# A change to a kernel

A Trainium2 kernel in raw Bass for eight cores. Each change is traced through the code before it is run; then its result is given, and at the end why.

## The inputs

From the reference program:

~~~python
D_MODEL = 2048
BATCH = 4
SEQ = 2048
DEPTH = 1
DEC_BATCH = 128
DEC_SEQ = 8
PAST_LEN = 16384
CHUNK = 128
A_GROUPS = 4
A_GROUP_DIM = 256
A_WIDTH = A_GROUPS * A_GROUP_DIM
R_HEADS = 8
R_QK_DIM = 128
R_V_DIM = 256
R_QK_WIDTH = R_HEADS * R_QK_DIM
R_V_WIDTH = R_HEADS * R_V_DIM
R_CHUNK = 128
N_MEM = 256
M_HEADS = 4
M_HEAD_DIM = 256
M_WIDTH = M_HEADS * M_HEAD_DIM
N_BRANCH = 3
D_FF = -(-8 * D_MODEL // (3 * 256)) * 256
ALPHA = (2.0 * DEPTH) ** 0.25
BETA = (8.0 * DEPTH) ** -0.25
ROPE_BASE = 10000.0
LN_EPS = 1e-5
OFF_AU = N_BRANCH * D_MODEL
OFF_AV = OFF_AU + A_WIDTH
OFF_RQ = OFF_AV + A_WIDTH
OFF_RK = OFF_RQ + R_QK_WIDTH
OFF_RV = OFF_RK + R_QK_WIDTH
OFF_RG = OFF_RV + R_V_WIDTH
OFF_MQ = OFF_RG + R_V_WIDTH
IN_WIDTH = OFF_MQ + M_WIDTH
def setup_inputs(seed: int = 0) -> dict:
    key = jax.random.key(seed)
    ks = jax.random.split(key, 32)
    f32 = jnp.float32
    def nrm(k, shape, scale):
        return jax.random.normal(k, shape, f32) * scale
    L = DEPTH
    return {
        'x_prompt': nrm(ks[0], (BATCH, SEQ, D_MODEL), 1.0),
        'x_sample': nrm(ks[1], (DEC_BATCH, DEC_SEQ, D_MODEL), 1.0),
        'mem_prompt': nrm(ks[2], (BATCH, N_MEM, D_MODEL), 1.0),
        'state_ret': nrm(ks[3], (L, DEC_BATCH, R_HEADS, R_QK_DIM, R_V_DIM), 0.1),
        'cache_mem_k': nrm(ks[4], (L, DEC_BATCH, N_MEM, M_HEADS, M_HEAD_DIM), 1.0),
        'cache_mem_v': nrm(ks[5], (L, DEC_BATCH, N_MEM, M_HEADS, M_HEAD_DIM), 1.0),
        'w_in': nrm(ks[6], (L, D_MODEL, IN_WIDTH), D_MODEL ** -0.5),
        'sgu_ln_g': 1.0 + nrm(ks[7], (L, A_GROUPS, A_GROUP_DIM), 0.02),
        'sgu_ln_b': nrm(ks[8], (L, A_GROUPS, A_GROUP_DIM), 0.02),
        'sgu_w': nrm(ks[9], (L, A_GROUPS, CHUNK, CHUNK), CHUNK ** -0.5),
        'sgu_b': 1.0 + nrm(ks[10], (L, A_GROUPS, CHUNK), 0.02),
        'w_proj_a': nrm(ks[11], (L, A_WIDTH, D_MODEL), BETA * A_WIDTH ** -0.5),
        'ret_gn_g': 1.0 + nrm(ks[12], (L, R_V_WIDTH), 0.02),
        'w_proj_b': nrm(ks[13], (L, R_V_WIDTH, D_MODEL), BETA * R_V_WIDTH ** -0.5),
        'w_mem_k': nrm(ks[14], (L, D_MODEL, M_WIDTH), D_MODEL ** -0.5),
        'w_mem_v': nrm(ks[15], (L, D_MODEL, M_WIDTH), D_MODEL ** -0.5),
        'w_proj_c': nrm(ks[16], (L, M_WIDTH, D_MODEL), BETA * M_WIDTH ** -0.5),
        'w_out': nrm(ks[17], (L, D_MODEL, D_MODEL), BETA * D_MODEL ** -0.5),
        'ln1_g': 1.0 + nrm(ks[18], (L, D_MODEL), 0.02),
        'ln1_b': nrm(ks[19], (L, D_MODEL), 0.02),
        'w_ffn_gate': nrm(ks[20], (L, D_MODEL, D_FF), D_MODEL ** -0.5),
        'w_ffn_up': nrm(ks[21], (L, D_MODEL, D_FF), D_MODEL ** -0.5),
        'w_ffn_down': nrm(ks[22], (L, D_FF, D_MODEL), BETA * D_FF ** -0.5),
        'ln2_g': 1.0 + nrm(ks[23], (L, D_MODEL), 0.02),
        'ln2_b': nrm(ks[24], (L, D_MODEL), 0.02),
    }
~~~

## The kernel

This version passes the check below. Parts that the changes do not touch are left out, as marked.

~~~python
import contextlib
import math
import numpy as np
import concourse.bass as bass
import concourse.mybir as mybir
from concourse.bass_utils import run_bass_kernel_spmd
F32 = mybir.dt.float32
BF16 = mybir.dt.bfloat16
AF = mybir.ActivationFunctionType
ALU = mybir.AluOpType
AX = mybir.AxisListType
D = 2048
NPRE = 8
NOWN = 8
NT = NOWN + 1
NTOK = NT * 128
OFF_AU = 3 * D
OFF_AV = OFF_AU + 1024
OFF_RQ = OFF_AV + 1024
OFF_RK = OFF_RQ + 1024
OFF_RV = OFF_RK + 1024
OFF_RG = OFF_RV + 2048
OFF_MQ = OFF_RG + 2048
IN_W = OFF_MQ + 1024
D_FF = 5632
ALPHA = 2.0 ** 0.25
EPS = 1e-5
ARENA_WORDS = 53200
TG = [(0, 512), (512, 512), (1024, 128)]
class Signal:
    def __init__(self, sem, counts, by):
        self.sem, self.counts, self.by, self.n = sem, counts, by, 0
    def __call__(self, *key):
        self.n += self.by
        self.counts[key] = self.n
        return self.sem, self.by
    def __getitem__(self, key):
        return self.sem, self.counts.get(key if isinstance(key, tuple) else (key,), self.by)
    def now(self):
        return self.sem, self.n
class Banks:
    def __init__(self, tiles, ids, where, held):
        self.tiles, self.ids, self.where, self.held, self.i = tiles, ids, where, held, 0
    def take(self, t, what, key, freed):
        b = self.ids[self.i % len(self.ids)]
        self.i += 1
        if b in self.held:
            signal, at = self.held[b]
            t.wait_ge(*signal[at])
        self.held[b] = freed
        self.where[(what,) + key] = b
        return self.tiles[b]
def build_program(counts, where):
    nc = bass.Bass("TRN2", target_bir_lowering=False)
    def din(name, shape):
        return nc.dram_tensor(name, list(shape), F32, kind="ExternalInput").ap()
    def dout(name, shape):
        return nc.dram_tensor(name, list(shape), F32, kind="ExternalOutput").ap()
# ... lines 59 to 72 left out
    w_out = din("w_out", [4, 128, 16, 512])
# ... lines 74 to 79 left out
    vec_ln = din("vec_ln", [1, 4 * 2048])
# ... lines 81 to 89 left out
    def xrows(i):
        return x_own[i * 128:(i + 1) * 128, :] if i < NOWN else x_smp[:, :]
    def yrows(i):
        return y_own[i * 128:(i + 1) * 128, :] if i < NOWN else y_smp[:, :]
    with contextlib.ExitStack() as es:
        arena = es.enter_context(nc.sbuf_tensor("arena", [128, ARENA_WORDS], F32))[:, :]
        ps = [es.enter_context(nc.psum_tensor("ps%d" % i, [128, 512], F32))[:, :] for i in range(8)]
        held = {}
        def sig(name, by=1):
            return Signal(es.enter_context(nc.semaphore(name)), counts.setdefault(name, {}), by)
        def landing(name, n=1):
            return [sig("%s_in%d" % (name, i), 16) for i in range(n)]
        def banks(ids):
            return Banks(ps, ids, where, held)
        def bank(what, *key):
            return ps[where.get((what,) + key, 0)]
        def f32(a, n):
            return arena[:, a:a + n]
        def bf(a, n):
            return arena[:, a:a + n].bitcast(BF16)
# ... lines 110 to 112 left out
        ident, maskT_p, maskT_s = cb[:, 0:128], cb[:, 128:256], cb[:, 256:384]
# ... lines 114 to 119 left out
        CFP = f32(R0 + 8192, 2048).rearrange("p (w t d) -> p w t d", w=2, t=8)
# ... lines 121 to 126 left out
        CFO = f32(R0, 2304).rearrange("p (w t d) -> p w t d", w=2, t=9)
# ... lines 128 to 130 left out
        at = [R0 + 6400]
        def place(n):
            at[0] += n
            return at[0] - n
# ... lines 135 to 152 left out
        WV = bf(24304, 8192).rearrange("p (k n) -> p k n", k=16)
        LNA = f32(32496, 2048)
        BSB = f32(34544, 1024).rearrange("p (w g i) -> p w g i", w=2, g=4)
        WSF = f32(35568, 1024).rearrange("p (w g i) -> p w g i", w=2, g=4)
        WSB = bf(36592, 512).rearrange("p (w g i) -> p w g i", w=2, g=4)
# ... lines 158 to 176 left out
        pT = [bf(37136 + i * 128, 128).rearrange("p (t n) -> p t n", t=2) for i in range(4)]
        kin = [bf(37648 + i * 1024, 1024) for i in range(8)]
        kTb = [x.rearrange("p (k m) -> p k m", k=8) for x in kin]
        vin = [x.rearrange("p (t f) -> p t f", t=2) for x in kin]
        qmb = [bf(47888 + i * 512, 512).rearrange("p (k n) -> p k n", k=8) for i in range(2)]
        mT = bf(28912, 9216).rearrange("p (k n) -> p k n", k=16)
        NSLOT = 14
        slots = [bf(38128 + i * 512, 512).rearrange("p (k n) -> p k n", k=8) for i in range(NSLOT)]
        sgm = [f32(45296 + i * 512, 512) for i in range(3)]
        accm = [f32(46832 + i * 512, 512) for i in range(2)]
        R = [f32(X0 + i * 2048, 2048) for i in range(NT)]
        LNT = f32(19696, 4096)
        WO = [bf(a, 4096).rearrange("p (k n) -> p k n", k=16) for a in (38128, 42224, 46320, 23792)]
        xres = [f32(50416 + i * 512, 512) for i in range(3)]
        lst = [f32(51952 + i * 32, 32) for i in range(2)]
        x1b = [bf(27888, 1024), bf(52016, 1024)]
        GC = 4
        NG = 44 // GC
        hT = [bf(23792 + i * 2304, 2304).rearrange("p (k n) -> p k n", k=GC) for i in range(2)]
        wgu = [bf(38128 + i * 1024, 1024).rearrange("p (k n) -> p k n", k=16) for i in range(6)]
        wd = [bf(44272 + i * 1024, 1024).rearrange("p (k n) -> p k n", k=GC) for i in range(4)]
        sgt = [f32(48368 + i * 512, 512) for i in range(3)]
# ... lines 199 to 215 left out
        c_pe, c_act, c_dve = sig("c_pe"), sig("c_act"), sig("c_dve")
        kin_in = landing("kin", 8)
        slot_in = landing("slot", NSLOT)
        vstep = sig("dve_step")
        m_pe, m_act, m_dve = sig("m_pe"), sig("m_act"), sig("m_dve")
        ln_in, wo_in, xres_in = sig("ln_in", 16), landing("wo", 4), landing("xres", 3)
        o_pe, o_act, o_dve, o_pool, y_out = sig("o_pe"), sig("o_act"), sig("o_dve"), sig("o_pool"), sig("y_out", 16)
        wgu_in, wd_in = landing("wgu", 6), landing("wd", 4)
        f_pe, f_act, f_dve = sig("f_pe"), sig("f_act"), sig("f_dve")
        block = es.enter_context(nc.Block())
        b_items = [(h, i) for h in range(8) for i in range(NT)]
        def head_at(step):
            return step // NT if step % NT == 3 and step // NT < 8 else None
        def item(step, lag):
            return b_items[step - lag] if 0 <= step - lag < len(b_items) else None
        def nth(h, i):
            return h * NT + i
        def decay(h, n):
            return math.exp(n * math.log1p(-(2.0 ** (-5.0 - h))))
        def by_act(h, i):
            return nth(h, i) % 2 == 0
        m_groups = (("g0", (4, 5)), ("a", (0,)), ("g1", (6, 7)), ("b", (1, 2)), ("g2", (8, 9)), ("c", (3,)))
        def pe_use(h, i):
            return ds_mm[h, 7] if i == NOWN else dT_mm[h, i]
        def o_of_cast(c):
            return o_mm[c // 8, c % 8]
        def pe_program(t):
            held.clear()
            ring = banks(range(8))
            def over(p, gi):
                return p[:, 0:TG[gi][1]].rearrange("p (i n) -> p i n", n=128)
            def toks(src, k, gi):
                o, n = TG[gi]
                return src[:, o // 128:(o + n) // 128, k, :] if src is xT else src[:, k, o:o + n]
# ... lines 250 to 393 left out
            def turn_p(ring_, i, hh):
                t.wait_ge(*c_dve["p", i, hh])
                p = ring_.take(t, "pT", (i, hh), (c_dve if hh % 2 else c_act, ("pT", i, hh))).bitcast(BF16)
                t.transpose(p[:, 0:128], pbf[hh][:, 0:128], ident)
                t.transpose(p[:, 128:256], pbf[hh][:, 128:256], ident).then_inc(*c_pe("pT", i, hh))
            for step in range(len(c_items) + 2):
# ... lines 400 to 408 left out
                if step >= 2:
# ... lines 410 to 412 left out
                    for q in range(2):
                        for mt in range(2):
                            x = t.matmul(p[:, q * 128:(q + 1) * 128], vp[:, mt, (2 * hh + q) * 128:(2 * hh + q + 1) * 128],
                                         pT[hh][:, mt, :], start=mt == 0, stop=mt == 1)
                    x.then_inc(*c_pe("c", i, hh))
            acc = [banks((hh,)).take(t, "s", (8, hh), (c_act, ("ex", 8, hh))) for hh in range(4)]
            ring_k = banks((4, 5, 6, 7))
            for b in range(16):
                t.wait_ge(*kin_in[b % 8][b])
                t.wait_ge(*c_dve["qmb", b])
                for hh in range(4):
                    for q in range(2):
                        x = t.matmul(acc[hh][:, 0:256], qmb[b % 2][:, 2 * hh + q, :], kTb[b % 8][:, 2 * hh + q, :],
                                     start=b == 0 and q == 0, stop=b == 15 and q == 1)
                x.then_inc(*c_pe("sb", b))
            for hh in range(4):
                turn_p(ring_k, 8, hh)
# ... lines 430 to 432 left out
            for b in range(16):
                t.wait_ge(*kin_in[b % 8][16 + b])
                for ec in range(8):
                    for mt in range(2):
                        x = t.matmul(acc[ec // 4][:, (ec % 4) * 128 + 8 * b:(ec % 4) * 128 + 8 * b + 8],
                                     vin[b % 8][:, mt, ec * 128:(ec + 1) * 128], pT[ec // 2][:, mt, 8 * b:8 * b + 8],
                                     start=mt == 0, stop=mt == 1)
                x.then_inc(*c_pe("pv", b))
            t.wait_ge(*c_act["cs", 0])
            t.wait_ge(*c_dve["cs", 1])
            for m in range(16):
                for q in range(10):
                    t.wait_ge(*slot_in[(m * 10 + q) % NSLOT][m, q])
                for gi, (o, n) in enumerate(TG):
                    for name, qs in m_groups:
                        src = {"a": aT, "b": bT, "c": cT}.get(name, xT)
                        p = ring.take(t, "m" + name, (m, gi), (m_act if name[0] == "g" else m_dve, (name, m, gi)))
                        nk = 8 * len(qs)
                        for k in range(nk):
                            w = slots[(m * 10 + qs[k // 8]) % NSLOT]
                            x = t.matmul(over(p, gi) if src is xT else p[:, 0:n], w[:, k % 8, :], toks(src, k, gi), start=k == 0, stop=k == nk - 1)
                        x.then_inc(*m_pe(name, m, gi))
            t.wait_ge(*m_dve["m", 15, 2])
            for step in range(NT + 1):
                if step < NT:
                    i = step
                    for n in range(4):
                        t.wait_ge(*wo_in[n][0])
                        p = ring.take(t, "y", (i, n), (o_dve, ("r", i, n)))
                        for k in range(16):
                            x = t.matmul(p, mT[:, k, i * 128:(i + 1) * 128], WO[n][:, k, :], start=k == 0, stop=k == 15)
                        x.then_inc(*o_pe("o", i, n))
                if step:
                    i = step - 1
                    t.wait_ge(*o_act["xb", i])
                    for hf in range(2):
                        p = ring.take(t, "x1", (i, hf), (o_dve if hf else o_act, ("x1", i))).bitcast(BF16)
                        for k in range(8):
                            kk = hf * 8 + k
                            x = t.transpose(p[:, k * 128:(k + 1) * 128], x1b[i % 2][:, kk * 128:(kk + 1) * 128], ident)
                        x.then_inc(*o_pe("xt", i, hf))
            t.wait_ge(*o_act["x1", 8])
            t.wait_ge(*o_dve["x1", 8])
            for g in range(NG):
                for cl in range(GC):
                    c = g * GC + cl
                    t.wait_ge(*wgu_in[2 * c % 6][c])
                    t.wait_ge(*wgu_in[(2 * c + 1) % 6][c])
                    for gi, (o, n) in enumerate(TG):
                        for q, name in enumerate("gu"):
                            p = ring.take(t, "f" + name, (c, gi), (f_dve, ("h", c, gi)) if q else (f_act, ("s", c, gi)))
                            for k in range(16):
                                x = t.matmul(p[:, 0:n], wgu[(2 * c + q) % 6][:, k, :], mT[:, k, o:o + n], start=k == 0, stop=k == 15)
                            x.then_inc(*f_pe(name, c, gi))
                t.wait_ge(*f_dve["h", g * GC + GC - 1, 2])
                for n in range(4):
                    t.wait_ge(*wd_in[n][g])
                order = [(n, i) for n in range(4) for i in range(NT)]
                for n, i in (order if g < NG - 1 else sorted(order, key=lambda z: z[1])):
                    p = ring.take(t, "d", (g, n, i), (f_dve, ("d", g, n, i)))
                    for k in range(GC):
                        x = t.matmul(p, hT[g % 2][:, k, i * 128:(i + 1) * 128], wd[n][:, k, :], start=k == 0, stop=k == GC - 1)
                    x.then_inc(*f_pe("d", g, n, i))
        def act_program(a):
            def copy(dst, src):
                return a.activation(dst, src, AF.Copy)
            a.wait_ge(*cs_in[0])
            for j in range(64):
                h, i = j // 8, j % 8
                a.wait_ge(*kv0_mm[h, i])
                if j >= 2:
                    a.wait_ge(*rot0[(j - 2) // 8, (j - 2) % 8])
                a.activation(kf0[j % 2], bank("kv0", h, i)[:, 0:128], AF.Copy, scale=kscale[:, h:h + 1]).then_inc(*kf0_ev(h, i))
                if j >= 3:
                    a.wait_ge(*d0_mm[(j - 3) // 8, (j - 3) % 8])
                copy(vb0[j % 3], bank("kv0", h, i)[:, 128:384]).then_inc(*vb0_ev(h, i))
            a.wait_ge(*t0_up[7, 7])
            def cast_state(h, i):
                c = h * 8 + i
                if c >= 2:
                    a.wait_ge(*o_of_cast(c - 2))
                a.activation(S_bf[c % 2], Tall[:, h, :], AF.Copy, scale=decay(h, 128)).then_inc(*S_cast(h, i))
            for step in range(len(b_items) + 4):
                h = head_at(step)
                if h is not None:
                    cast_state(h, 0)
                    for i in range(NT):
                        a.wait_ge(*g_mm[h, i])
                        if h:
                            a.wait_ge(*b_dve["bg", h - 1, i])
                        a.activation(sg_f[i], bank("g", h, i)[:, 0:256], AF.Silu).then_inc(*g_silu(h, i))
                it = item(step, 0)
                if it:
# ... lines 526 to 593 left out
            for j in range(4):
# ... lines 595 to 599 left out
                if j < 2:
                    for cc in (0, 2):
                        a.wait_ge(*c_pe["kT", j, cc])
                        copy(kTp[:, j * 4 + cc, :], bank("kT", j, cc)[:, 0:256]).then_inc(*c_act("kT", j, cc))
            for c in range(8):
                for gi, (o, n) in enumerate(TG):
                    if (c * 3 + gi) % 2 == 0:
                        a.wait_ge(*c_pe["qm", c, gi])
                        copy(qmT[:, c, o:o + n], bank("qm", c, gi)[:, 0:n]).then_inc(*c_act("qm", c, gi))
            def exp_of(i, hh):
                st = sst[:, hh, :]
                a.wait_ge(*c_dve["mx", i, hh])
                a.activation(pex[hh], bank("s", i, hh)[:, 0:256], AF.Exp, bias=st[:, 1:2], scale=1.0 / 16.0,
                             accum_out=st[:, 2:3]).then_inc(*c_act("ex", i, hh))
            def p_turned(i, hh):
                a.wait_ge(*c_pe["pT", i, hh])
                if i and i < NOWN:
                    a.wait_ge(*c_pe["c", i - 1, hh])
                copy(pT[hh], bank("pT", i, hh).bitcast(BF16)[:, 0:256].rearrange("p (t n) -> p t n", t=2)).then_inc(*c_act("pT", i, hh))
            c_items = [(i, hh) for i in range(NOWN) for hh in range(4)]
            for step in range(len(c_items) + 2):
# ... lines 621 to 624 left out
                if step >= 2 and c_items[step - 2][1] % 2 == 1:
                    i, hh = c_items[step - 2]
                    a.wait_ge(*c_pe["c", i, hh])
                    copy(cT[:, 2 * hh:2 * hh + 2, i * 128:(i + 1) * 128],
                         bank("c", i, hh)[:, 0:256].rearrange("p (j n) -> p j n", j=2)).then_inc(*c_act("c", i, hh))
            for hh in range(4):
                exp_of(8, hh)
                if hh % 2 == 0:
                    p_turned(8, hh)
            a.wait_ge(*c_pe["pv", 15])
            copy(cT[:, 0:4, 1024:1152], bank("cs", 0).rearrange("p (k n) -> p k n", k=4)).then_inc(*c_act("cs", 0))
            for m in range(16):
                for gi, (o, n) in enumerate(TG):
                    for br, name in enumerate(("g0", "g1", "g2")):
                        a.wait_ge(*m_pe[name, m, gi])
                        if m or gi:
                            a.wait_ge(*m_dve["abc"[br], m - (gi == 0), (gi - 1) % 3])
                        a.activation(sgm[br][:, 0:n], bank("m" + name, m, gi)[:, 0:n], AF.Sigmoid).then_inc(*m_act(name, m, gi))
            def norm(at):
                j = at[1]
                a.wait_ge(*o_dve[("var",) + at])
                a.activation(lst[j % 2][:, 27:28], lst[j % 2][:, 26:27], AF.Sqrt).then_inc(*o_act("sq", *at))
                a.wait_ge(*o_dve[("nb",) + at])
                a.activation(R[j], R[j], AF.Identity, bias=lst[j % 2][:, 29:30], scale=lst[j % 2][:, 28:29]).then_inc(*o_act("id", *at))
            for step in range(NT + 1):
                if step < NT:
                    i = step
                    norm(("o", i))
                    a.wait_ge(*o_pool["b", "o", i])
                    if i >= 2:
                        a.wait_ge(*o_pe["xt", i - 2, 1])
                    copy(x1b[i % 2], R[i]).then_inc(*o_act("xb", i))
                    a.activation(R[i], R[i], AF.Copy, scale=ALPHA).then_inc(*o_act("rs", i))
                if step:
                    i = step - 1
                    a.wait_ge(*o_pe["xt", i, 0])
                    copy(mT[:, 0:8, i * 128:(i + 1) * 128],
                         bank("x1", i, 0).bitcast(BF16).rearrange("p (k n) -> p k n", k=8)).then_inc(*o_act("x1", i))
            for c in range(44):
                for gi, (o, n) in enumerate(TG):
                    j = c * 3 + gi
                    a.wait_ge(*f_pe["g", c, gi])
                    if j >= 3:
                        a.wait_ge(*f_dve["h", c - 1, gi])
                    a.activation(sgt[j % 3][:, 0:n], bank("fg", c, gi)[:, 0:n], AF.Silu).then_inc(*f_act("s", c, gi))
            for i in range(NT):
                norm(("f", i))
        def dve_program(v):
            step_ = vstep
            def rotary(dst, src, nqk, cos, sin, t1, t2, signal, *key):
                cs_ = cos.to_broadcast([128, nqk, 128])
                sa = sin[:, :, 0:64].to_broadcast([128, nqk, 64])
                sb = sin[:, :, 64:128].to_broadcast([128, nqk, 64])
                v.tensor_tensor(t1, src, cs_, ALU.mult)
                v.tensor_tensor(t2[:, :, 0:64], src[:, :, 64:128], sa, ALU.mult)
                v.tensor_tensor(t2[:, :, 64:128], src[:, :, 0:64], sb, ALU.mult).then_inc(*step_())
                v.wait_ge(*step_.now())
                v.tensor_tensor(dst, t1, t2, ALU.add).then_inc(*signal(*key))
            v.memset(Tall, 0.0).then_inc(*step_())
            v.wait_ge(*step_.now())
            v.wait_ge(*cfp_in["s"])
            one = lambda x: x.rearrange("p (j d) -> p j d", j=1)
            for step in range(65):
# ... lines 688 to 696 left out
                if step:
# ... lines 698 to 701 left out
                    v.scalar_tensor_tensor(Tall[:, h, :], Tall[:, h, :], decay(h, 128), bank("d0", h, i)[:, 0:256],
                                           ALU.mult, ALU.add).then_inc(*t0_up(h, i))
            v.wait_ge(*cb_in[0])
            v.wait_ge(*vb0_ev[7, 7])
            v.wait_ge(*cfo_in["s"])
            for step in range(len(b_items) + 4):
                h = head_at(step)
                if h is not None:
                    v.wait_ge(*gng_in[h % 2][h])
                    for i in range(NT):
                        v.wait_ge(*g_silu[h, i])
                        v.tensor_tensor(sg_f[i], sg_f[i], gng[h % 2], ALU.mult).then_inc(*b_dve("sg", h, i))
                it = item(step, 0)
                if it:
# ... lines 716 to 767 left out
                    v.tensor_scalar(on_f, p, g[:, 6:7], g[:, 10:11], ALU.subtract, ALU.mult).then_inc(*b_dve("on", h, i))
# ... lines 769 to 857 left out
                        v.tensor_copy(qmT[:, c, o:o + n], bank("qm", c, gi)[:, 0:n]).then_inc(*c_dve("qm", c, gi))
            def softmax_max(i, hh):
                st = sst[:, hh, :]
                v.wait_ge(*c_pe[("sb", 15) if i == NOWN else ("s", i, hh)])
                if i:
                    v.wait_ge(*c_dve["p", i - 1, hh])
                v.reduce_max(st[:, 0:1], bank("s", i, hh)[:, 0:256], AX.X).then_inc(*step_())
                v.wait_ge(*step_.now())
                v.tensor_scalar(st[:, 1:2], st[:, 0:1], -1.0 / 16.0, None, ALU.mult)
                v.memset(st[:, 2:3], 0.0).then_inc(*c_dve("mx", i, hh))
            def softmax_p(i, hh):
                st = sst[:, hh, :]
                v.wait_ge(*c_act["ex", i, hh])
                v.reciprocal(st[:, 3:4], st[:, 2:3]).then_inc(*step_())
                v.wait_ge(*step_.now())
                if i:
                    v.wait_ge(*c_pe["pT", i - 1, hh])
                v.tensor_scalar(pbf[hh], pex[hh], st[:, 3:4], None, ALU.mult).then_inc(*c_dve("p", i, hh))
            def p_turned(i, hh):
                v.wait_ge(*c_pe["pT", i, hh])
                if i and i < NOWN:
                    v.wait_ge(*c_pe["c", i - 1, hh])
                v.tensor_copy(pT[hh], bank("pT", i, hh).bitcast(BF16)[:, 0:256].rearrange("p (t n) -> p t n", t=2)
                              ).then_inc(*c_dve("pT", i, hh))
            c_items = [(i, hh) for i in range(NOWN) for hh in range(4)]
            for step in range(len(c_items) + 2):
# ... lines 884 to 888 left out
                if step >= 2 and c_items[step - 2][1] % 2 == 0:
                    i, hh = c_items[step - 2]
                    v.wait_ge(*c_pe["c", i, hh])
                    v.tensor_copy(cT[:, 2 * hh:2 * hh + 2, i * 128:(i + 1) * 128],
                                  bank("c", i, hh)[:, 0:256].rearrange("p (j n) -> p j n", j=2)).then_inc(*c_dve("c", i, hh))
            for n in range(2):
                v.wait_ge(*mst_out[n][n + 2])
            for b in range(16):
                if b >= 2:
                    v.wait_ge(*c_pe["sb", b - 2])
                v.tensor_tensor(qmb[b % 2], qmT[:, :, 1024:1152], blockmask[:, b:b + 1, :].to_broadcast([128, 8, 128]), ALU.mult
                                ).then_inc(*c_dve("qmb", b))
            for hh in range(4):
                softmax_max(8, hh)
                softmax_p(8, hh)
                if hh % 2:
                    p_turned(8, hh)
            v.wait_ge(*c_pe["pv", 15])
            v.tensor_copy(cT[:, 4:8, 1024:1152], bank("cs", 1).rearrange("p (k n) -> p k n", k=4)).then_inc(*c_dve("cs", 1))
            v.wait_ge(*c_act["cs", 0])
            for m in range(16):
                for gi, (o, n) in enumerate(TG):
                    x0, x1 = accm[0][:, 0:n], accm[1][:, 0:n]
                    v.wait_ge(*m_act["g0", m, gi])
                    v.wait_ge(*m_pe["a", m, gi])
                    if m or gi:
                        v.wait_ge(*m_dve["m", m - (gi == 0), (gi - 1) % 3])
                    v.tensor_tensor(x0, sgm[0][:, 0:n], bank("ma", m, gi)[:, 0:n], ALU.mult).then_inc(*m_dve("a", m, gi))
                    v.wait_ge(*m_act["g1", m, gi])
                    v.wait_ge(*m_pe["b", m, gi])
                    v.tensor_tensor(x1, sgm[1][:, 0:n], bank("mb", m, gi)[:, 0:n], ALU.mult).then_inc(*m_dve("b", m, gi))
                    v.wait_ge(*m_dve["b", m, gi])
                    v.tensor_tensor(x0, x0, x1, ALU.add).then_inc(*step_())
                    v.wait_ge(*step_.now())
                    v.wait_ge(*m_act["g2", m, gi])
                    v.wait_ge(*m_pe["c", m, gi])
                    v.tensor_tensor(x1, sgm[2][:, 0:n], bank("mc", m, gi)[:, 0:n], ALU.mult).then_inc(*m_dve("c", m, gi))
                    v.wait_ge(*m_dve["c", m, gi])
                    v.tensor_tensor(mT[:, m, o:o + n], x0, x1, ALU.add).then_inc(*m_dve("m", m, gi))
            def norm(at):
                j = at[1]
                ls = lst[j % 2]
                for c in range(4):
                    y = v.bn_stats(ls[:, c * 6:(c + 1) * 6], R[j][:, c * 512:(c + 1) * 512])
                y.then_inc(*step_())
                v.wait_ge(*step_.now())
                v.bn_aggr(ls[:, 24:26], ls[:, 0:24]).then_inc(*step_())
                v.wait_ge(*step_.now())
                v.tensor_scalar(ls[:, 26:27], ls[:, 25:26], EPS, None, ALU.add).then_inc(*o_dve("var", *at))
                v.wait_ge(*o_act[("sq",) + at])
                v.reciprocal(ls[:, 28:29], ls[:, 27:28]).then_inc(*step_())
                v.wait_ge(*step_.now())
                v.scalar_tensor_tensor(ls[:, 29:30], ls[:, 24:25], -1.0, ls[:, 28:29], ALU.mult, ALU.mult).then_inc(*o_dve("nb", *at))
                v.wait_ge(*o_act[("id",) + at])
                v.wait_ge(*ln_in[at[0]])
                v.tensor_tensor(R[j], R[j], LNT[:, 0:2048], ALU.mult).then_inc(*o_dve("g", *at))
            for step in range(NT + 1):
                if step < NT:
                    i = step
                    for n in range(4):
                        x = i * 4 + n
                        v.wait_ge(*xres_in[x % 3][x])
                        v.wait_ge(*o_pe["o", i, n])
                        v.scalar_tensor_tensor(R[i][:, n * 512:(n + 1) * 512], xres[x % 3], ALPHA, bank("y", i, n),
                                               ALU.mult, ALU.add).then_inc(*o_dve("r", i, n))
                    v.wait_ge(*o_dve["r", i, 3])
                    norm(("o", i))
                if step:
                    i = step - 1
                    v.wait_ge(*o_pe["xt", i, 1])
                    v.tensor_copy(mT[:, 8:16, i * 128:(i + 1) * 128],
                                  bank("x1", i, 1).bitcast(BF16).rearrange("p (k n) -> p k n", k=8)).then_inc(*o_dve("x1", i))
            for g in range(NG):
                if g >= 2:
                    v.wait_ge(*f_pe["d", g - 2, 3, 8])
                for cl in range(GC):
                    c = g * GC + cl
                    for gi, (o, n) in enumerate(TG):
                        v.wait_ge(*f_act["s", c, gi])
                        v.wait_ge(*f_pe["u", c, gi])
                        v.tensor_tensor(hT[g % 2][:, cl, o:o + n], sgt[(c * 3 + gi) % 3][:, 0:n], bank("fu", c, gi)[:, 0:n],
                                        ALU.mult).then_inc(*f_dve("h", c, gi))
                order = [(n, i) for n in range(4) for i in range(NT)]
                for n, i in (order if g < NG - 1 else sorted(order, key=lambda z: z[1])):
                    v.wait_ge(*f_pe["d", g, n, i])
                    v.wait_ge(*(f_dve["d", g - 1, n, i] if g else o_act["rs", i]))
                    y = R[i][:, n * 512:(n + 1) * 512]
                    v.tensor_tensor(y, y, bank("d", g, n, i), ALU.add).then_inc(*f_dve("d", g, n, i))
                    if g == NG - 1 and n == 3:
                        v.wait_ge(*f_dve["d", g, 3, i])
                        norm(("f", i))
        def pool_program(g):
            def x_pre_tile(i):
                g.dma_start(out=xP[:, i, :, :], in_=xT_pre[i]).then_inc(*xp_in[i](0))
            def x_own_tile(i):
                g.dma_start(out=xT[:, i, :, :], in_=xT_own[i]).then_inc(*xo_in[i](0))
            def head_kv(h):
                g.dma_start(out=wkv[h % 2], in_=w_ret[h, :, :, 128:512]).then_inc(*wkv_in[h % 2](h))
            def head_all(h):
                g.dma_start(out=wh[h % 2], in_=w_ret[h]).then_inc(*wh_in[h % 2](h))
# ... lines 989 to 1015 left out
            for j in range(4):
                if j >= 2:
                    g.wait_ge(*c_pe["kT", j - 2, 3])
                g.dma_start(out=wkp[j % 2], in_=w_mem[j]).then_inc(*wkp_in[j % 2](j))
            for c in range(8):
                if c >= 3:
                    g.wait_ge(*c_pe["qm", c - 3, 2])
                g.dma_start(out=wq[c % 3], in_=w_mq[c]).then_inc(*wq_in[c % 3](c))
            g.wait_ge(*c_pe["mkv", 3, 1])
            for j in range(32):
                b = j % 16
                if j >= 8:
                    g.wait_ge(*(c_pe["sb", j - 8] if j < 24 else c_pe["pv", j - 24]))
                if j < 16:
                    g.dma_start(out=kTb[b % 8], in_=ckT[b]).then_inc(*kin_in[b % 8](j))
                else:
                    g.dma_start(out=vin[b % 8], in_=cvP[b]).then_inc(*kin_in[b % 8](j))
            g.wait_ge(*c_pe["pv", 15])
            whose = {q: name for name, qs in m_groups for q in qs}
            for m in range(16):
                for q in range(10):
                    j = m * 10 + q
                    if j >= NSLOT:
                        mo, qo = (j - NSLOT) // 10, (j - NSLOT) % 10
                        g.wait_ge(*m_pe[whose[qo], mo, 2])
                    g.dma_start(out=slots[j % NSLOT], in_=w_mix[m, :, 8 * q:8 * q + 8, :]).then_inc(*slot_in[j % NSLOT](m, q))
            g.wait_ge(*m_dve["m", 15, 2])
            for n in range(4):
                g.dma_start(out=WO[n], in_=w_out[n]).then_inc(*wo_in[n](0))
            def add_bias(at):
                j = at[1]
                g.wait_ge(*o_dve[("g",) + at])
                g.tensor_tensor(R[j], R[j], LNT[:, 2048:4096], ALU.add).then_inc(*o_pool("b", *at))
            for i in range(NT):
                add_bias(("o", i))
            for q in range(NG):
                if q == 0:
                    g.wait_ge(*o_pe["o", 8, 3])
                for c in range(q * GC, (q + 1) * GC):
                    if c >= 3:
                        g.wait_ge(*f_pe["u", c - 3, 2])
                    g.dma_start(out=wgu[2 * c % 6], in_=w_gu[c, :, 0, :, :]).then_inc(*wgu_in[2 * c % 6](c))
                    g.dma_start(out=wgu[(2 * c + 1) % 6], in_=w_gu[c, :, 1, :, :]).then_inc(*wgu_in[(2 * c + 1) % 6](c))
                for n in range(4):
                    if q:
                        g.wait_ge(*f_pe["d", q - 1, n, 8])
                    g.dma_start(out=wd[n], in_=w_fd[q, n]).then_inc(*wd_in[n](q))
            for i in range(NT):
                add_bias(("f", i))
        def sp_program(s):
# ... lines 1066 to 1074 left out
            for h in range(8):
                if h >= 2:
                    s.wait_ge(*b_dve["sg", h - 2, 8])
                s.dma_start(out=gng[h % 2], in_=vec_g[0:1, h * 256:(h + 1) * 256].partition_broadcast(128)).then_inc(*gng_in[h % 2](h))
                if h:
                    s.wait_ge(*s0_new[h - 1, 7])
# ... lines 1081 to 1087 left out
            s.wait_ge(*s0_out[7])
            s.dma_start(out=LNA, in_=vec_a[0:1, :].partition_broadcast(128)).then_inc(*atab_in("l"))
            s.dma_start(out=f32(34544, 1024), in_=sgu_bb[0:1, :].partition_broadcast(128)).then_inc(*atab_in("b"))
            s.dma_start(out=f32(35568, 1024), in_=sgu_wT.rearrange("j w g i -> j (w g i)")).then_inc(*atab_in("w"))
            s.wait_ge(*a_dve["ln", 8])
            s.dma_start(out=cv_s[:, :], in_=vg[0]).then_inc(*cvs_out(0))
            for j in range(4):
                s.wait_ge(*c_act["ms", j, 1])
                s.dma_start(out=(mv_o if j >= 2 else mk_o)[:, (j % 2) * 512:(j % 2 + 1) * 512].rearrange("(t p) n -> p t n", p=128),
                            in_=mst[j % 2]).then_inc(*mst_out[j % 2](j))
            s.wait_ge(*m_pe["c", 15, 2])
            s.dma_start(out=LNT, in_=vec_ln[0:1, 0:4096].partition_broadcast(128)).then_inc(*ln_in("o"))
            for x in range(4 * NT):
                i, n = x // 4, x % 4
                if x >= 3:
                    s.wait_ge(*o_dve["r", (x - 3) // 4, (x - 3) % 4])
                s.dma_start(out=xres[x % 3], in_=xrows(i)[:, n * 512:(n + 1) * 512]).then_inc(*xres_in[x % 3](x))
            s.wait_ge(*o_pool["b", "o", 8])
            s.dma_start(out=LNT, in_=vec_ln[0:1, 4096:8192].partition_broadcast(128)).then_inc(*ln_in("f"))
            for i in range(NT):
                s.wait_ge(*o_pool["b", "f", i])
                s.dma_start(out=yrows(i), in_=R[i]).then_inc(*y_out(i))
            s.wait_ge(*y_out.now())
# ... lines 1111 to 1116 left out
        def _(t):
            pe_program(t)
        @block.scalar
        def _(a):
            act_program(a)
        @block.vector
        def _(v):
            dve_program(v)
        @block.gpsimd
        def _(g):
            pool_program(g)
        @block.sync
        def _(s):
            sp_program(s)
# ... lines 1131 to 1164 left out
    ident = np.eye(128, dtype=f32)
# ... lines 1166 to 1173 left out
_NC_CACHE = {}
def kernel(x_prompt, x_sample, mem_prompt, state_ret, cache_mem_k, cache_mem_v,
# ... lines 1176 to 1179 left out
    A_ = lambda a: np.ascontiguousarray(np.asarray(a, dtype=f32))
# ... lines 1181 to 1183 left out
    def cols(w, n):
        return w.reshape(w.shape[0] // 128, 128, w.shape[1] // n, n).transpose(2, 1, 0, 3)
    def part(off, width, n):
        return cols(win[:, off:off + width], n)
    def rows_up(x):
        return np.ascontiguousarray(x.reshape(-1, 128, 16, 128).transpose(0, 3, 2, 1))
# ... lines 1190 to 1192 left out
    gu = [cols(A_(w_ffn_gate)[0], 128), cols(A_(w_ffn_up)[0], 128)]
# ... lines 1194 to 1211 left out
    sb_s = np.tile(sb[:, :8], (1, 16))
# ... lines 1213 to 1238 left out
    R = res.results
# ... lines 1240 to 1260 left out
~~~

## The check

Each version is built for the chip and then run in the instruction-level simulator with its race detector on. The run must end, and the outputs must be finite and agree with the reference within bounds. A version can fail by a data race, a semaphore race, a deadlock, NaN or inf, wrong values, a read of memory that it has not written, or a refusal by the build. The simulator fills memory that was never written with NaN and refuses most reads of bytes that still belong to an earlier tile.

## Change 1, to the kernel above

~~~diff
--- before.py
+++ after.py
@@ -180,15 +180,15 @@
         vin = [x.rearrange("p (t f) -> p t f", t=2) for x in kin]
         qmb = [bf(47888 + i * 512, 512).rearrange("p (k n) -> p k n", k=8) for i in range(2)]
         mT = bf(28912, 9216).rearrange("p (k n) -> p k n", k=16)
-        NSLOT = 14
+        NSLOT = 20
         slots = [bf(38128 + i * 512, 512).rearrange("p (k n) -> p k n", k=8) for i in range(NSLOT)]
-        sgm = [f32(45296 + i * 512, 512) for i in range(3)]
-        accm = [f32(46832 + i * 512, 512) for i in range(2)]
+        sgm = [f32(48368 + i * 512, 512) for i in range(3)]
+        accm = [f32(49904 + i * 512, 512) for i in range(2)]
         R = [f32(X0 + i * 2048, 2048) for i in range(NT)]
         LNT = f32(19696, 4096)
         WO = [bf(a, 4096).rearrange("p (k n) -> p k n", k=16) for a in (38128, 42224, 46320, 23792)]
-        xres = [f32(50416 + i * 512, 512) for i in range(3)]
-        lst = [f32(51952 + i * 32, 32) for i in range(2)]
+        xres = [f32(a, 512) for a in (50928, 51440, 50416)]
+        lst = [f32(528 + i * 32, 32) for i in range(NT)]
         x1b = [bf(27888, 1024), bf(52016, 1024)]
         GC = 4
         NG = 44 // GC
@@ -222,6 +222,11 @@
         o_pe, o_act, o_dve, o_pool, y_out = sig("o_pe"), sig("o_act"), sig("o_dve"), sig("o_pool"), sig("y_out", 16)
         wgu_in, wd_in = landing("wgu", 6), landing("wd", 4)
         f_pe, f_act, f_dve = sig("f_pe"), sig("f_act"), sig("f_dve")
+        o_blocks = [(i, 0) for i in range(NT)] + [(i, n) for i in range(NT) for n in (1, 2, 3)]
+        f_first = [(c, gi) for gi in range(3) for c in (0, 1)]
+        def f_chunks(g):
+            items = [(g * GC + cl, gi) for cl in range(GC) for gi in range(3)]
+            return f_first + items[6:] if g == 0 else items
         block = es.enter_context(nc.Block())
         b_items = [(h, i) for h in range(8) for i in range(NT)]
         def head_at(step):
@@ -452,38 +457,42 @@
                             w = slots[(m * 10 + qs[k // 8]) % NSLOT]
                             x = t.matmul(over(p, gi) if src is xT else p[:, 0:n], w[:, k % 8, :], toks(src, k, gi), start=k == 0, stop=k == nk - 1)
                         x.then_inc(*m_pe(name, m, gi))
-            t.wait_ge(*m_dve["m", 15, 2])
-            for step in range(NT + 1):
-                if step < NT:
-                    i = step
-                    for n in range(4):
-                        t.wait_ge(*wo_in[n][0])
-                        p = ring.take(t, "y", (i, n), (o_dve, ("r", i, n)))
+            def turn_x1(i):
+                t.wait_ge(*o_act["xb", i])
+                for hf in range(2):
+                    p = ring.take(t, "x1", (i, hf), (o_dve if hf else o_act, ("x1", i))).bitcast(BF16)
+                    for k in range(8):
+                        kk = hf * 8 + k
+                        x = t.transpose(p[:, k * 128:(k + 1) * 128], x1b[i % 2][:, kk * 128:(kk + 1) * 128], ident)
+                    x.then_inc(*o_pe("xt", i, hf))
+            for i, n in o_blocks:
+                if n == 0 and i % 4 == 0:
+                    t.wait_ge(*m_dve["m", 15, i // 4])
+                if i == 0:
+                    t.wait_ge(*wo_in[n][0])
+                p = ring.take(t, "y", (i, n), (o_dve, ("r", i, n)))
+                for k in range(16):
+                    x = t.matmul(p, mT[:, k, i * 128:(i + 1) * 128], WO[n][:, k, :], start=k == 0, stop=k == 15)
+                x.then_inc(*o_pe("o", i, n))
+                if n == 3 and i >= 2:
+                    turn_x1(i - 2)
+            turn_x1(7)
+            for g in range(NG):
+                for x, (c, gi) in enumerate(f_chunks(g)):
+                    o, n = TG[gi]
+                    if g == 0 and x in (0, 2, 4):
+                        if gi == 2:
+                            turn_x1(8)
+                        t.wait_ge(*o_act["x1", min(4 * gi + 3, 8)])
+                        t.wait_ge(*o_dve["x1", min(4 * gi + 3, 8)])
+                    if gi == 0:
+                        t.wait_ge(*wgu_in[2 * c % 6][c])
+                        t.wait_ge(*wgu_in[(2 * c + 1) % 6][c])
+                    for q, name in enumerate("gu"):
+                        p = ring.take(t, "f" + name, (c, gi), (f_dve, ("h", c, gi)) if q else (f_act, ("s", c, gi)))
                         for k in range(16):
-                            x = t.matmul(p, mT[:, k, i * 128:(i + 1) * 128], WO[n][:, k, :], start=k == 0, stop=k == 15)
-                        x.then_inc(*o_pe("o", i, n))
-                if step:
-                    i = step - 1
-                    t.wait_ge(*o_act["xb", i])
-                    for hf in range(2):
-                        p = ring.take(t, "x1", (i, hf), (o_dve if hf else o_act, ("x1", i))).bitcast(BF16)
-                        for k in range(8):
-                            kk = hf * 8 + k
-                            x = t.transpose(p[:, k * 128:(k + 1) * 128], x1b[i % 2][:, kk * 128:(kk + 1) * 128], ident)
-                        x.then_inc(*o_pe("xt", i, hf))
-            t.wait_ge(*o_act["x1", 8])
-            t.wait_ge(*o_dve["x1", 8])
-            for g in range(NG):
-                for cl in range(GC):
-                    c = g * GC + cl
-                    t.wait_ge(*wgu_in[2 * c % 6][c])
-                    t.wait_ge(*wgu_in[(2 * c + 1) % 6][c])
-                    for gi, (o, n) in enumerate(TG):
-                        for q, name in enumerate("gu"):
-                            p = ring.take(t, "f" + name, (c, gi), (f_dve, ("h", c, gi)) if q else (f_act, ("s", c, gi)))
-                            for k in range(16):
-                                x = t.matmul(p[:, 0:n], wgu[(2 * c + q) % 6][:, k, :], mT[:, k, o:o + n], start=k == 0, stop=k == 15)
-                            x.then_inc(*f_pe(name, c, gi))
+                            x = t.matmul(p[:, 0:n], wgu[(2 * c + q) % 6][:, k, :], mT[:, k, o:o + n], start=k == 0, stop=k == 15)
+                        x.then_inc(*f_pe(name, c, gi))
                 t.wait_ge(*f_dve["h", g * GC + GC - 1, 2])
                 for n in range(4):
                     t.wait_ge(*wd_in[n][g])
@@ -643,30 +652,32 @@
             def norm(at):
                 j = at[1]
                 a.wait_ge(*o_dve[("var",) + at])
-                a.activation(lst[j % 2][:, 27:28], lst[j % 2][:, 26:27], AF.Sqrt).then_inc(*o_act("sq", *at))
+                a.activation(lst[j][:, 27:28], lst[j][:, 26:27], AF.Sqrt).then_inc(*o_act("sq", *at))
                 a.wait_ge(*o_dve[("nb",) + at])
-                a.activation(R[j], R[j], AF.Identity, bias=lst[j % 2][:, 29:30], scale=lst[j % 2][:, 28:29]).then_inc(*o_act("id", *at))
-            for step in range(NT + 1):
-                if step < NT:
-                    i = step
-                    norm(("o", i))
-                    a.wait_ge(*o_pool["b", "o", i])
-                    if i >= 2:
-                        a.wait_ge(*o_pe["xt", i - 2, 1])
-                    copy(x1b[i % 2], R[i]).then_inc(*o_act("xb", i))
-                    a.activation(R[i], R[i], AF.Copy, scale=ALPHA).then_inc(*o_act("rs", i))
-                if step:
-                    i = step - 1
-                    a.wait_ge(*o_pe["xt", i, 0])
-                    copy(mT[:, 0:8, i * 128:(i + 1) * 128],
-                         bank("x1", i, 0).bitcast(BF16).rearrange("p (k n) -> p k n", k=8)).then_inc(*o_act("x1", i))
-            for c in range(44):
-                for gi, (o, n) in enumerate(TG):
-                    j = c * 3 + gi
-                    a.wait_ge(*f_pe["g", c, gi])
-                    if j >= 3:
-                        a.wait_ge(*f_dve["h", c - 1, gi])
-                    a.activation(sgt[j % 3][:, 0:n], bank("fg", c, gi)[:, 0:n], AF.Silu).then_inc(*f_act("s", c, gi))
+                a.activation(R[j], R[j], AF.Identity, bias=lst[j][:, 29:30], scale=lst[j][:, 28:29]).then_inc(*o_act("id", *at))
+            def x1_turned(i):
+                a.wait_ge(*o_pe["xt", i, 0])
+                copy(mT[:, 0:8, i * 128:(i + 1) * 128],
+                     bank("x1", i, 0).bitcast(BF16).rearrange("p (k n) -> p k n", k=8)).then_inc(*o_act("x1", i))
+            for i in range(NT):
+                norm(("o", i))
+                a.wait_ge(*o_pool["b", "o", i])
+                if i >= 2:
+                    a.wait_ge(*o_pe["xt", i - 2, 1])
+                copy(x1b[i % 2], R[i]).then_inc(*o_act("xb", i))
+                a.activation(R[i], R[i], AF.Copy, scale=ALPHA).then_inc(*o_act("rs", i))
+                if i >= 2:
+                    x1_turned(i - 2)
+            x1_turned(7)
+            f_items = [it for g in range(NG) for it in f_chunks(g)]
+            for j, (c, gi) in enumerate(f_items):
+                n = TG[gi][1]
+                if j == 4:
+                    x1_turned(8)
+                a.wait_ge(*f_pe["g", c, gi])
+                if j >= 3:
+                    a.wait_ge(*f_dve[("h",) + f_items[j - 3]])
+                a.activation(sgt[j % 3][:, 0:n], bank("fg", c, gi)[:, 0:n], AF.Silu).then_inc(*f_act("s", c, gi))
             for i in range(NT):
                 norm(("f", i))
         def dve_program(v):
@@ -927,10 +938,11 @@
                     v.tensor_tensor(mT[:, m, o:o + n], x0, x1, ALU.add).then_inc(*m_dve("m", m, gi))
             def norm(at):
                 j = at[1]
-                ls = lst[j % 2]
-                for c in range(4):
-                    y = v.bn_stats(ls[:, c * 6:(c + 1) * 6], R[j][:, c * 512:(c + 1) * 512])
-                y.then_inc(*step_())
+                ls = lst[j]
+                if at[0] == "f":
+                    for c in range(4):
+                        y = v.bn_stats(ls[:, c * 6:(c + 1) * 6], R[j][:, c * 512:(c + 1) * 512])
+                    y.then_inc(*step_())
                 v.wait_ge(*step_.now())
                 v.bn_aggr(ls[:, 24:26], ls[:, 0:24]).then_inc(*step_())
                 v.wait_ge(*step_.now())
@@ -942,32 +954,34 @@
                 v.wait_ge(*o_act[("id",) + at])
                 v.wait_ge(*ln_in[at[0]])
                 v.tensor_tensor(R[j], R[j], LNT[:, 0:2048], ALU.mult).then_inc(*o_dve("g", *at))
-            for step in range(NT + 1):
-                if step < NT:
-                    i = step
-                    for n in range(4):
-                        x = i * 4 + n
-                        v.wait_ge(*xres_in[x % 3][x])
-                        v.wait_ge(*o_pe["o", i, n])
-                        v.scalar_tensor_tensor(R[i][:, n * 512:(n + 1) * 512], xres[x % 3], ALPHA, bank("y", i, n),
-                                               ALU.mult, ALU.add).then_inc(*o_dve("r", i, n))
-                    v.wait_ge(*o_dve["r", i, 3])
+            def x1_turned(i):
+                v.wait_ge(*o_pe["xt", i, 1])
+                v.tensor_copy(mT[:, 8:16, i * 128:(i + 1) * 128],
+                              bank("x1", i, 1).bitcast(BF16).rearrange("p (k n) -> p k n", k=8)).then_inc(*o_dve("x1", i))
+            for x, (i, n) in enumerate(o_blocks):
+                v.wait_ge(*xres_in[x % 3][x])
+                v.wait_ge(*o_pe["o", i, n])
+                v.scalar_tensor_tensor(R[i][:, n * 512:(n + 1) * 512], xres[x % 3], ALPHA, bank("y", i, n),
+                                       ALU.mult, ALU.add).then_inc(*o_dve("r", i, n))
+                v.wait_ge(*o_dve["r", i, n])
+                y = v.bn_stats(lst[i][:, n * 6:(n + 1) * 6], R[i][:, n * 512:(n + 1) * 512])
+                y.then_inc(*step_())
+                if n == 3:
                     norm(("o", i))
-                if step:
-                    i = step - 1
-                    v.wait_ge(*o_pe["xt", i, 1])
-                    v.tensor_copy(mT[:, 8:16, i * 128:(i + 1) * 128],
-                                  bank("x1", i, 1).bitcast(BF16).rearrange("p (k n) -> p k n", k=8)).then_inc(*o_dve("x1", i))
+                    if i >= 2:
+                        x1_turned(i - 2)
+            x1_turned(7)
             for g in range(NG):
                 if g >= 2:
                     v.wait_ge(*f_pe["d", g - 2, 3, 8])
-                for cl in range(GC):
-                    c = g * GC + cl
-                    for gi, (o, n) in enumerate(TG):
-                        v.wait_ge(*f_act["s", c, gi])
-                        v.wait_ge(*f_pe["u", c, gi])
-                        v.tensor_tensor(hT[g % 2][:, cl, o:o + n], sgt[(c * 3 + gi) % 3][:, 0:n], bank("fu", c, gi)[:, 0:n],
-                                        ALU.mult).then_inc(*f_dve("h", c, gi))
+                for x, (c, gi) in enumerate(f_chunks(g)):
+                    o, n = TG[gi]
+                    if g == 0 and x == 4:
+                        x1_turned(8)
+                    v.wait_ge(*f_act["s", c, gi])
+                    v.wait_ge(*f_pe["u", c, gi])
+                    v.tensor_tensor(hT[g % 2][:, c % GC, o:o + n], sgt[(g * GC * 3 + x) % 3][:, 0:n], bank("fu", c, gi)[:, 0:n],
+                                    ALU.mult).then_inc(*f_dve("h", c, gi))
                 order = [(n, i) for n in range(4) for i in range(NT)]
                 for n, i in (order if g < NG - 1 else sorted(order, key=lambda z: z[1])):
                     v.wait_ge(*f_pe["d", g, n, i])
@@ -1039,8 +1053,10 @@
                         mo, qo = (j - NSLOT) // 10, (j - NSLOT) % 10
                         g.wait_ge(*m_pe[whose[qo], mo, 2])
                     g.dma_start(out=slots[j % NSLOT], in_=w_mix[m, :, 8 * q:8 * q + 8, :]).then_inc(*slot_in[j % NSLOT](m, q))
+            g.wait_ge(*m_pe["c", 14, 2])
+            g.dma_start(out=WO[0], in_=w_out[0]).then_inc(*wo_in[0](0))
             g.wait_ge(*m_dve["m", 15, 2])
-            for n in range(4):
+            for n in range(1, 4):
                 g.dma_start(out=WO[n], in_=w_out[n]).then_inc(*wo_in[n](0))
             def add_bias(at):
                 j = at[1]
@@ -1095,12 +1111,14 @@
                 s.wait_ge(*c_act["ms", j, 1])
                 s.dma_start(out=(mv_o if j >= 2 else mk_o)[:, (j % 2) * 512:(j % 2 + 1) * 512].rearrange("(t p) n -> p t n", p=128),
                             in_=mst[j % 2]).then_inc(*mst_out[j % 2](j))
-            s.wait_ge(*m_pe["c", 15, 2])
-            s.dma_start(out=LNT, in_=vec_ln[0:1, 0:4096].partition_broadcast(128)).then_inc(*ln_in("o"))
-            for x in range(4 * NT):
-                i, n = x // 4, x % 4
+            s.wait_ge(*c_pe["qm", 7, 2])
+            for x, (i, n) in enumerate(o_blocks):
+                if x == 2:
+                    s.wait_ge(*m_pe["c", 15, 2])
+                    s.dma_start(out=LNT, in_=vec_ln[0:1, 0:4096].partition_broadcast(128)).then_inc(*ln_in("o"))
+                    s.wait_ge(*m_dve["m", 15, 2])
                 if x >= 3:
-                    s.wait_ge(*o_dve["r", (x - 3) // 4, (x - 3) % 4])
+                    s.wait_ge(*o_dve[("r",) + o_blocks[x - 3]])
                 s.dma_start(out=xres[x % 3], in_=xrows(i)[:, n * 512:(n + 1) * 512]).then_inc(*xres_in[x % 3](x))
             s.wait_ge(*o_pool["b", "o", 8])
             s.dma_start(out=LNT, in_=vec_ln[0:1, 4096:8192].partition_broadcast(128)).then_inc(*ln_in("f"))
~~~

### Trace

1. Hunks in order.
   - `NSLOT` 14 to 20; `sgm`, `accm`, `xres` and `lst` move, and `lst` gets nine entries.
   - New lists `o_blocks`, `f_first`, `f_chunks`.
   - PE: output blocks reordered (n=0 of every tile first), `turn_x1` lags by two, tile 8 is turned inside the FFN; the single `m` wait is split.
   - ACT: `norm` on `lst[j]`, `x1_turned` lagged, FFN order from `f_items`.
   - DVE: `bn_stats` per block, same lags and order.
   - Pool: `WO[0]` loads after `m_pe["c", 14, 2]`.
   - SP: `xres` 0 and 1 load after `c_pe["qm", 7, 2]`.

2. Addresses in words. Slots 38128..48368, sgm 48368..49904, accm 49904..50928, xres[0] 50928..51440, xres[1] 51440..51952, xres[2] 50416..50928 (= accm[1]), x1b[1] 52016..53040, below 53200. WO[0] is slots 0..7, WO[1] slots 8..15, WO[2] 46320..50416 covers slots 16..19, sgm and accm[0]. In the mix phase no two live buffers overlap.

3. Do the larger slots or moved sgm hit attention data? kin ends at 45840 and qmb is 47888..48912. Pool starts slots after `g.wait_ge(*c_pe["pv", 15])`, behind all sb matmuls that read qmb. The first sgm write follows `m_pe["g0",0,0]`, later still on PE; the Trainium skill states that matmuls complete in program order. DVE waited `mst_out` before writing qmb, so that output DMA is also behind PE's count. Nothing remains open among the printed buffers.

4. Slot reuse. j=20 is (m=2, q=0), slot 0, with mo=0, qo=0: it waits `m_pe["a",0,2]`. A middle one, m=8 q=5, waits g0 of m=6. The last, j=159, is slot 19 and waits g2 of m=13. Each waits for the gi=2 use of the same q two m earlier, and one DMA per slot is in flight on its own semaphore.

5. Is `WO[0]` too early? m=14 uses j=140..149, slots 0..9; m=15 uses slots 10..19. WO[0] covers 0..7 only. `c` is last in `m_groups`, so `m_pe["c",14,2]` means every m=14 matmul has ended. m=15 does not touch these bytes. WO[1..3] still wait for `m_dve["m",15,2]`, which covers sgm and accm reads.

6. Early xres. x=0 and 1 go to 50928..51952 once qm ends on PE. Accm ends at 50928, so the mix phase does not touch them. Which attention buffers lived there is left out. Printed bounds help: between mT's base 28912 and pT at 37136 there are 8224 words, exactly qmT 4608, kTp 1024, vp 1024, pex 1024, pbf 512 and 32 for sst, if packed. What remains, such as wq, has its last read at `qm`, matching the wait chosen. mst needs waits before qmb for both halves, so it overlaps qmb and ends below 49936. This is consistent but not proved. xres[2] shares accm[1]; SP waits `m_dve["m",15,2]` at x==2 first.

7. lst at 528..816. R spans 9×2048 and LNT starts at 19696, so X0 can be at most 1264, provided R and LNT are disjoint. The words below hold constants whose addresses are left out. Ident must stay alive; three 128-column bf16 matrices take 192 words, and a 16×128 bf16 blockmask takes 1024, which would cover 528..816. Blockmask is last read by DVE at qmb 15, long before `bn_stats`. The printed lines leave the exact place open.

8. First output blocks. (0,0) waits `m_dve["m",15,0]`, (4,0) gi=1, (8,0) gi=2; tiles 0..3, 4..7 and 8 match TG. The semaphore counts in DVE order, so earlier m are included. The dropped full wait also protected PSUM, but `ring.take` waits on the `held` signal of each bank, m_act or m_dve. R writes follow `o_pe["o",...]`, behind all mix matmuls on PE, so aT, bT, cT and xT are no longer read. LNT still waits `m_pe["c",15,2]`.

9. mT overwrite. PE issues `turn_x1(i-2)` after (i,3), so tile i-2's four output matmuls are finished when ACT and DVE write its columns after `xt`. x1b[i%2]: ACT waits `xt, i-2, 1` before copying tile i. For i=2 PE reaches turn_x1(0) after (2,3), requiring only `xb 0`.

10. Cycle in the lag? ACT at i waits xt(i-2); PE's turn needs xb(i-2) and o(i,3); the latter's bank needs older `r` or x1(i-3). DVE reaches x1_turned(i-3) after norm(i-1), and ACT after rs(i-1); both need only xt(i-3), issued after o(i-1,3). Taken in the order of `o_blocks`, with each turn behind (i,3), every edge points to earlier work. Pool's biases follow DVE's `g`. No cycle.

11. FFN start. f_first is (0,0),(1,0),(0,1),(1,1),(0,2),(1,2). PE waits x1 3, x1 7, then turns 8 and waits x1 8 at x=4. ACT places x1_turned(8) before j=4 and DVE before x=4, so items 0..3 drain first. The two x1 banks are those of item 0, freed by `s` and `h`. Tile 8 writes columns 1024..1151 while items 0..3 read 0..1023. c=3's wgu waits u(0,2), the fifth item, which needs the c=0 weights and, behind (1,0) on PE, the c=1 weights; Pool issues both before that wait.

12. sgt: ACT uses j%3 and waits `h` of f_items[j-3]; DVE uses (g*12+x)%3, the same j. hT uses c%4, and (3,2) remains last in g=0, so PE's `h` wait is complete. wgu over WO waits o(8,3), still the last output block. hT[1] overlaps x1b[0] at 27888, but is written in g=1, after DVE saw xt(8,1).

13. Statistics. Each `bn_stats` waits `r,i,n`, increments step_, and norm waits `step_.now()` after n=3, covering all four chunks. In "f" all four are recomputed. ACT's `var` and `nb` waits and DVE's `id` wait order R and lst[j]. One lst per tile removes the clash that early n=0 blocks would have caused.

14. xres afterwards: block x waits `r` of o_blocks[x-3], the same buffer; DVE indexes by the same x. Per-buffer semaphores have one load in flight.

15. No printed line produces a fault. The riskiest accesses are lst at 528 and the early xres loads, resting partly on hidden placements; the `qm` wait closes the latter if wq was the occupant. The forecast is a pass.

Verdict before the run: it passes the check (chance of passing: 83 in 100).

### Result

The version passed the check.

## Why change 1 passed

A near version failed with a data race:

~~~text
RaceCondition: Single-core race (core 0)
WRITE(arena) without proper synchronization with prior op READ(arena) which is DVE instruction #2075, but this WRITE is only synchronized with DVE instructions through #2072. The current op is SDMA packets on HWDGE queue of SP (qSPDynamicHW) engines 0,1,2,3,4,5,6,7,8,9,10,11,12,13,14,15 (#39 on engine 0).
Prior Instruction I-27529 : DVE TensorTensor out=[dt.bfloat16@arena_set+75616:[[106400, 128], [1, 512]]] in=[dt.float32@arena_set+49904:[[53200, 128], [1, 512]], dt.float32@arena_set+50416:[[53200, 128], [1, 512]]] op=AluOpType.add  update:S[m_dve]++1
[cut]
~~~

From that version to this one:

~~~diff
--- before.py
+++ after.py
@@ -188,5 +188,5 @@
         LNT = f32(19696, 4096)
         WO = [bf(a, 4096).rearrange("p (k n) -> p k n", k=16) for a in (38128, 42224, 46320, 23792)]
-        xres = [f32(50416 + i * 512, 512) for i in range(3)]
+        xres = [f32(a, 512) for a in (50928, 51440, 50416)]
         lst = [f32(528 + i * 32, 32) for i in range(NT)]
         x1b = [bf(27888, 1024), bf(52016, 1024)]
@@ -1112,7 +1112,10 @@
                 s.dma_start(out=(mv_o if j >= 2 else mk_o)[:, (j % 2) * 512:(j % 2 + 1) * 512].rearrange("(t p) n -> p t n", p=128),
                             in_=mst[j % 2]).then_inc(*mst_out[j % 2](j))
-            s.wait_ge(*m_pe["c", 15, 2])
-            s.dma_start(out=LNT, in_=vec_ln[0:1, 0:4096].partition_broadcast(128)).then_inc(*ln_in("o"))
+            s.wait_ge(*c_pe["qm", 7, 2])
             for x, (i, n) in enumerate(o_blocks):
+                if x == 2:
+                    s.wait_ge(*m_pe["c", 15, 2])
+                    s.dma_start(out=LNT, in_=vec_ln[0:1, 0:4096].partition_broadcast(128)).then_inc(*ln_in("o"))
+                    s.wait_ge(*m_dve["m", 15, 2])
                 if x >= 3:
                     s.wait_ge(*o_dve[("r",) + o_blocks[x - 3]])
~~~

The weakest place is the 512 words at 50416, held by `accm[1]` in the mix phase and by one `xres` buffer after it. Here that buffer is `xres[2]`, first loaded at `x == 2`, after `s.wait_ge(*m_dve["m", 15, 2])`, so every mix add has finished reading it. `xres[0]` and `xres[1]` lie at 50928..51952, above `accm`, and may load earlier.

In the near version `xres[0]` sat at 50416, and SP had waited only for `m_pe["c", 15, 2]`. The message names a DVE add reading 49904 and 50416 and writing bf16 offset 75616. That is 2·28912 + 15·1152 + 512, the final add of m=15, gi=1. The writer is printed only as an SP DMA, but the code leaves only `x = 0`: behind that wait `LNT` lies at 19696..23792, and every later load of `xres[0]` waits for an `r` count that DVE gives after this add.

The PE count proves little about DVE. The `c` matmul of (15, 2) reuses the bank taken eight takes earlier, that of `b` at (15, 1). Counting back from #2075 over `c` and the plain add gives #2072, the instruction the message prints. From the code and message, a PE count inside the mix loop orders the loop's DVE work only through the bank wait. In the earlier kernel `accm` at 46832..47856 did not overlap `xres`.

The trace in hindsight. The forecast was right. Step 6 decided it: "xres[2] shares accm[1]; SP waits `m_dve["m",15,2]` at x==2 first". Step 10 has one wrong index: with five takes per tile once the turns run, the bank of (i, 3) was last held by the turn of tile i-4, not i-3, and by an older `r` block when i is below 4. The edge still points to an earlier take, so its conclusion of no cycle stands. Step 6's "ends below 49936" for `mst` does follow if both halves overlap `qmb`, since 1024 words that start below 48912 end below 49936; but that overlap is itself inferred from the waits, as the placement is not printed. The old occupants of the early `xres` words in step 6 and of the `lst` words in step 7 rested on left-out lines too. The pass settles, for this simulator run, that neither raised a race or a wrong value. The chip was not run.

To carry over. When a buffer moves onto words that another engine reads late, check that the load waits on that reader's own count, or on a count whose engine had waited for it; a PE count vouches for DVE only up to the last DVE count that PE had waited for, itself or through another engine, here that of the reused bank.
